# A change to a kernel

A Trainium2 kernel in Tile. Each change is traced through the code before it is run; then its result is given, and at the end why.

## The inputs

From the reference program:

~~~python
D_MODEL = 1024
BATCH = 1
SEQ = 256
DEPTH = 2
D_MIX = D_MODEL
D_CONV = D_MIX // 4
D_POOL = D_MIX // 4
D_ATTN = D_MIX // 2
N_HEADS = 4
HEAD_DIM = D_ATTN // (2 * N_HEADS)
V_DIM = 2 * HEAD_DIM
CONV_WIDTH = 31
POOL_WINDOWS = (2, 4, 8, 16)
N_POOL_GROUPS = len(POOL_WINDOWS)
POOL_GROUP_DIM = D_POOL // N_POOL_GROUPS
D_FF = 256 * ((8 * D_MODEL // 3 + 255) // 256)
D_IN = 2 * D_CONV + D_POOL + 3 * D_ATTN
Q_BLOCK = 128
NORM_EPS = 1e-6
kernel_name = "hybrid_conv_pool_diffattn_encoder"
_drawn_inputs = setup_inputs
def setup_inputs(seed: int = 0) -> dict:
    key = jax.random.key(seed)
    ks = iter(jax.random.split(key, 32))
    def nrm(shape, scale):
        return jax.random.normal(next(ks), shape, jnp.float32) * scale
    def gain(shape):
        return 1.0 + 0.02 * jax.random.normal(next(ks), shape, jnp.float32)
    L = DEPTH
    return {
        "x": nrm((BATCH, SEQ, D_MODEL), 1.0),
        "ffn1_norm": gain((L, D_MODEL)),
        "ffn1_w_gate": nrm((L, D_MODEL, D_FF), D_MODEL ** -0.5),
        "ffn1_w_up": nrm((L, D_MODEL, D_FF), D_MODEL ** -0.5),
        "ffn1_w_down": nrm((L, D_FF, D_MODEL), D_FF ** -0.5),
        "mix_norm": gain((L, D_MODEL)),
        "w_in": nrm((L, D_MODEL, D_IN), D_MODEL ** -0.5),
        "conv_dw": nrm((L, CONV_WIDTH, D_CONV), CONV_WIDTH ** -0.5),
        "conv_dw_bias": nrm((L, D_CONV), 0.02),
        "conv_ln_gain": gain((L, D_CONV)),
        "conv_ln_bias": nrm((L, D_CONV), 0.02),
        "pool_w": nrm((L, N_POOL_GROUPS, POOL_GROUP_DIM, POOL_GROUP_DIM), POOL_GROUP_DIM ** -0.5),
        "pool_scale": 1.0 + 0.1 * jax.random.normal(next(ks), (L, D_POOL), jnp.float32),
        "q_norm": gain((L, HEAD_DIM)),
        "k_norm": gain((L, HEAD_DIM)),
        "lambda_q1": nrm((L, HEAD_DIM), 0.1),
        "lambda_k1": nrm((L, HEAD_DIM), 0.1),
        "lambda_q2": nrm((L, HEAD_DIM), 0.1),
        "lambda_k2": nrm((L, HEAD_DIM), 0.1),
        "attn_subln": gain((L, V_DIM)),
        "w_out": nrm((L, D_MIX, D_MODEL), D_MIX ** -0.5),
        "ffn2_norm": gain((L, D_MODEL)),
        "ffn2_w_gate": nrm((L, D_MODEL, D_FF), D_MODEL ** -0.5),
        "ffn2_w_up": nrm((L, D_MODEL, D_FF), D_MODEL ** -0.5),
        "ffn2_w_down": nrm((L, D_FF, D_MODEL), D_FF ** -0.5),
        "post_norm": gain((L, D_MODEL)),
    }
def setup_inputs(seed=0):
    import zlib
    import numpy as np
    out = dict(_drawn_inputs(seed))
    spreads = {}
    factors = {'ffn1_norm': 3.661,
     'conv_dw_bias': 3.641,
     'conv_ln_gain': 6.276,
     'conv_ln_bias': 6.417,
     'q_norm': 4.612,
     'k_norm': 4.516,
     'attn_subln': 4.428,
     'ffn2_norm': 5.508}
    for name, (base, spread) in spreads.items():
        noise = np.random.default_rng([zlib.crc32(name.encode()), seed]).standard_normal(out[name].shape)
        drawn = base * np.exp(spread * noise) if base else spread * noise
        out[name] = __import__('jax').numpy.asarray(drawn.astype(out[name].dtype))
    for name, factor in factors.items():
        out[name] = (out[name] * factor).astype(out[name].dtype)
    return out
~~~

## The kernel

This version passes the check below. Lines that stand in the diff are not repeated here, as marked.

~~~python
# ... lines 1 to 5 stand in the diff
from concourse._compat import with_exitstack
F32 = mybir.dt.float32
F32R = mybir.dt.float32r
AF = mybir.ActivationFunctionType
ALU = mybir.AluOpType
AX = mybir.AxisListType
P = 128
SEQ = 256
D = 1024
FF = 2816
NFB = FF // P
DEPTH = 2
NH = 4
EPS = 1e-6
CW = 31
PADC = CW // 2
WINDOWS = (2, 4, 8, 16)
PPAD = 8
C_FFN1, C_MIX, C_FFN2, C_POST = 0, 8, 16, 24
C_DW = 32
C_DWB = C_DW + 2 * CW
C_LNG = C_DWB + 2
C_LNB = C_LNG + 2
C_PSC = C_LNB + 2
C_QG = C_PSC + 2
C_KG = C_QG + 1
C_SUB = C_KG + 1
NPAR = C_SUB + 1
PIECES_PER_LAYER = 2 * (NFB + NFB // 2) + 9 + 4
class WeightStream:
    LOOK = 5
    def __init__(self, nc, src, raw_pool, hi_pool, lo_pool):
        self.nc, self.src = nc, src
        self.raw_pool, self.hi_pool, self.lo_pool = raw_pool, hi_pool, lo_pool
        self.n = src.shape[0]
        self.ready = []
    def _issue(self):
        nc, i = self.nc, len(self.ready)
        raw = self.raw_pool.tile([P, 2048], F32, tag="raw", name=f"raw{i}")
        nc.sync.dma_start(raw, self.src[i])
        hi = self.hi_pool.tile([P, 2048], F32R, tag="hi", name=f"whi{i}")
        lo = self.lo_pool.tile([P, 2048], F32R, tag="lo", name=f"wlo{i}")
        for h in range(2):
            s = slice(h * 1024, h * 1024 + 1024)
            nc.scalar.copy(hi[:, s], raw[:, s])
            nc.vector.tensor_sub(lo[:, s], raw[:, s], hi[:, s].bitcast(F32))
        self.ready.append((hi, lo))
    def get(self, i):
        while len(self.ready) < min(self.n, i + self.LOOK):
            self._issue()
        return self.ready[i]
@with_exitstack
def trunk_kernel(
    ctx: ExitStack,
    tc: tile.TileContext,
    x_in: bass.AP,
    weights: bass.AP,
    params: bass.AP,
    pool_w: bass.AP,
    lambdas: bass.AP,
    post_rows: bass.AP,
    consts: bass.AP,
    out: bass.AP,
):
    nc = tc.nc
    cpool = ctx.enter_context(tc.tile_pool(name="cpool", bufs=1))
    rawp = ctx.enter_context(tc.tile_pool(name="rawp", bufs=2))
    hip = ctx.enter_context(tc.tile_pool(name="hip", bufs=5))
    lop = ctx.enter_context(tc.tile_pool(name="lop", bufs=5))
    slab = ctx.enter_context(tc.tile_pool(name="slab", bufs=31))
# ... lines 76 to 87 stand in the diff
        if scale is None:
            nc.scalar.copy(dst_hi, src)
            nc.vector.tensor_sub(dst_lo, src, dst_hi.bitcast(F32))
        else:
            nc.scalar.activation(dst_hi, src, AF.Copy, scale=scale)
            nc.vector.scalar_tensor_tensor(
                out=dst_lo, in0=src, scalar=scale, in1=dst_hi.bitcast(F32),
                op0=ALU.mult, op1=ALU.subtract,
            )
    def mm3(acc, a, b, first, last):
        nc.tensor.matmul(acc, lhsT=a[0], rhs=b[0], start=first, stop=False)
        nc.tensor.matmul(acc, lhsT=a[0], rhs=b[1], start=False, stop=False)
        nc.tensor.matmul(acc, lhsT=a[1], rhs=b[0], start=False, stop=last)
    x = [[cpool.tile([P, 512], F32, tag=f"x{t}{c}", name=f"x{t}{c}") for c in range(2)] for t in range(2)]
    for c in range(2):
        for t in range(2):
            nc.sync.dma_start(x[t][c], x_in[t * P:(t + 1) * P, c * 512:(c + 1) * 512])
    cst = cpool.tile([P, P + NH * 384 + 512], F32, tag="cst", name="cst")
    nc.scalar.dma_start(cst[:, :P], consts[:, :P])
    par = cpool.tile([P, DEPTH * NPAR], F32, tag="par", name="par")
    nc.scalar.dma_start(par, params)
    ident = cst[:, :P]
    def slope_dist(h, t):
        o = P + h * 384 + (1 - t) * P
        return cst[:, o:o + 256]
# ... lines 113 to 120 stand in the diff
    nc.gpsimd.memset(mhalf, -0.5)
    stream = WeightStream(nc, weights, rawp, hip, lop)
    stream.get(0)
    nc.gpsimd.dma_start(cst[:, P:], consts[:, P:])
    lam_in = slab_tile("lam_in", F32)
# ... lines 126 to 149 stand in the diff
            self.xT = [None] * 8
            self.ss = small.tile([P, 2, 2], F32, tag="ss", name=f"{name}_ss")
            if post is not None:
                self.ssg = small.tile([P, 2, 2], F32, tag="ssg", name=f"{name}_ssg")
# ... lines 154 to 160 stand in the diff
                        nc.tensor.transpose(
                            tr[:, j * 256 + t * P:j * 256 + (t + 1) * P], x[t][c][:, k * P:(k + 1) * P], ident)
                for j in range(2):
                    k = c * 4 + kp * 2 + j
                    s = slab_tile(f"{name}_xT{k}")
                    split(s[:, :256], s[:, 256:], tr[:, j * 256:(j + 1) * 256], self.gains[:, k:k + 1])
# ... lines 167 to 196 stand in the diff
                for c in range(2):
                    for t in range(2):
                        nc.vector.tensor_scalar(x[t][c], x[t][c], rp[:, t:t + 1], None, op0=ALU.mult)
    pos = [0]
    def next_piece():
        pos[0] += 1
        return stream.get(pos[0] - 1)
    def ffn(norm, name, on_chunk):
        hT = []
# ... lines 206 to 212 stand in the diff
            for half, ks in order:
                acc = (pg, pu)[half]
                for k in ks:
                    o = half * 1024 + k * P
                    mm3(acc[:, :SEQ], (wh[:, o:o + P], wl[:, o:o + P]), xT[k], k == 0, k == 7)
            if j == 0:
                norm.factor()
                rh = small.tile([P, 2], F32, tag="rh", name=f"{name}_rh")
                nc.vector.tensor_scalar(rh, norm.r, 0.5, None, op0=ALU.mult)
            t = tmp.tile([P, 2, SEQ], F32, tag="gu", name=f"{name}_t{j}", bufs=3)
            nc.vector.tensor_mul(t[:, 0], pg[:, :SEQ], norm.r_bc)
            nc.scalar.activation(t[:, 1], t[:, 0], AF.Silu)
            nc.vector.tensor_mul(t[:, 0], t[:, 1], pu[:, :SEQ])
            s = slab_tile(f"{name}_hT{j}")
            split(s[:, :256], s[:, 256:], t[:, 0])
            hT.append((s[:, :256], s[:, 256:]))
        acc = None
        for i in range(NFB // 2):
            wh, wl = next_piece()
            for half in range(2):
# ... lines 233 to 239 stand in the diff
                        o = (s % 4) * 512
                        h = tuple(v[:, t * P:(t + 1) * P] for v in hT[k])
                        mm3(acc[t], h, (wh[:, o:o + 512], wl[:, o:o + 512]), k == 0, k == NFB - 1)
                if s0 % NFB == NFB - 2:
                    for t in range(2):
                        nc.vector.scalar_tensor_tensor(
                            out=x[t][c], in0=acc[t], scalar=rh[:, t:t + 1], in1=x[t][c],
                            op0=ALU.mult, op1=ALU.add)
                    on_chunk(c)
    def mixer(l, norm, neg_lam, q_gain, sub_gain, on_chunk):
        name = f"mx{l}"
        xT = norm.xT
        yT = [None] * 8
        pw_raw = slab_tile(f"{name}_pwr", F32)[:, :256]
        nc.gpsimd.dma_start(pw_raw, pool_w[:, l * 256:(l + 1) * 256])
        pw = slab_tile(f"{name}_pw")
        split(pw[:, :256], pw[:, 256:], pw_raw)
        def gemm_T(acc, piece, half):
# ... lines 258 to 351 stand in the diff
            if g == 0:
                res = s2
                nc.gpsimd.tensor_tensor(
                    s4[64:, lo_c:hi_c], s2[64:, lo_c - 1:hi_c - 1], s2[64:, lo_c + 1:hi_c + 1], op=ALU.add)
                nc.gpsimd.tensor_copy(s2[64:, lo_c:hi_c], s4[64:, lo_c:hi_c])
            else:
                s8 = slab_tile(f"{name}_s8{g}", F32)[:, :W]
                s16 = slab_tile(f"{name}_s16{g}", F32)[:, :W]
                res = s8
                nc.gpsimd.tensor_tensor(s4[:, 2:W - 1], s2[:, 1:W - 2], s2[:, 3:W], op=ALU.add)
                nc.gpsimd.tensor_tensor(s8[:, 4:W - 3], s4[:, 2:W - 5], s4[:, 6:W - 1], op=ALU.add)
                nc.gpsimd.tensor_tensor(
                    s16[64:, lo_c:hi_c], s8[64:, lo_c - 4:hi_c - 4], s8[64:, lo_c + 4:hi_c + 4], op=ALU.add)
                nc.gpsimd.tensor_copy(s8[64:, lo_c:hi_c], s16[64:, lo_c:hi_c])
# ... lines 366 to 432 stand in the diff
        for g in range(2):
            nc.vector.tensor_sub(cv[g], cv[g], pm[:, :SEQ])
# ... lines 435 to 457 stand in the diff
            for c in range(2):
                for t in range(2):
                    for j in range(2):
                        ki = i * 2 + j
                        o = (j * 2 + c) * 512
                        h = tuple(a[:, t * P:(t + 1) * P] for a in yT[korder[ki]])
                        mm3(acc[t][c], h, (wh[:, o:o + 512], wl[:, o:o + 512]), ki == 0, ki == 7)
        for c in range(2):
            for t in range(2):
                nc.vector.tensor_add(x[t][c], x[t][c], acc[t][c])
            on_chunk(c)
    norm = Norm(pcol(0, C_FFN1, 8), "n0a")
    for c in range(2):
        norm.chunk(c)
    lam_p = slab_tile("lam_p", F32)[:, :256].rearrange("p (a b c) -> p a b c", a=DEPTH, b=2)
    lam_s = cpool.tile([P, DEPTH, 2], F32, tag="lam_s", name="lam_s")
    neg_lam = cpool.tile([P, DEPTH], F32, tag="neg_lam", name="neg_lam")
    derived = cpool.tile([P, DEPTH, 2], F32, tag="derived", name="derived")
    for l in range(DEPTH):
        linit = 0.8 - 0.6 * math.exp(-0.3 * l)
        nc.gpsimd.tensor_tensor(lam_p[:, l], lam_in[:, l, 0:4:2], lam_in[:, l, 1:4:2], op=ALU.mult)
        nc.vector.tensor_reduce(lam_s[:, l], lam_p[:, l], axis=AX.X, op=ALU.add)
        nc.scalar.activation(lam_s[:, l], lam_s[:, l], AF.Exp)
        nc.gpsimd.tensor_tensor(neg_lam[:, l:l + 1], lam_s[:, l, 1:2], lam_s[:, l, 0:1], op=ALU.subtract)
        nc.gpsimd.tensor_scalar(neg_lam[:, l:l + 1], neg_lam[:, l:l + 1], 1.0, -linit, op0=ALU.mult, op1=ALU.add)
        nc.gpsimd.tensor_scalar(derived[:, l, 0:1], pcol(l, C_QG), -0.125, 0.0, op0=ALU.mult, op1=ALU.add)
        nc.gpsimd.tensor_scalar(derived[:, l, 1:2], pcol(l, C_SUB), 1.0 - linit, 0.0, op0=ALU.mult, op1=ALU.add)
    gcomb = cpool.tile([P, 8], F32, tag="gcomb", name="gcomb")
    nc.gpsimd.tensor_tensor(gcomb, pcol(0, C_POST, 8), pcol(1, C_FFN1, 8), op=ALU.mult)
    for l in range(DEPTH):
        nxt = Norm(pcol(l, C_MIX, 8), f"n{l}m")
        ffn(norm, f"f{l}a", nxt.chunk)
        norm, nxt = nxt, Norm(pcol(l, C_FFN2, 8), f"n{l}b")
        post = load_post(l)
        mixer(l, norm, neg_lam[:, l:l + 1], derived[:, l, 0:1], derived[:, l, 1:2], nxt.chunk)
        norm = nxt
        if l + 1 < DEPTH:
            nxt = Norm(gcomb, f"n{l + 1}a", post=post)
            ffn(norm, f"f{l}b", nxt.chunk)
            norm = nxt
            continue
        ss = small.tile([P, 2, 2], F32, tag="ss", name="fin_ss")
# ... lines 500 to 511 stand in the diff
                nc.vector.scalar_tensor_tensor(
                    out=x[t][c], in0=x[t][c], scalar=r[:, t:t + 1], in1=post[:, c * 512:(c + 1) * 512],
# ... lines 514 to 520 stand in the diff
        u = wu.reshape(8, P, NFB, P).transpose(2, 1, 0, 3)
        gu = np.stack([g, u], axis=2).reshape(NFB, P, 2048)
        d = wd.reshape(NFB, P, 2, 512).transpose(2, 0, 1, 3).reshape(NFB // 2, 4, P, 512)
        return [gu, d.transpose(0, 2, 1, 3).reshape(NFB // 2, P, 2048)]
    def blocks(w, cols):
        b = [w[:, c:c + P].reshape(8, P, P).transpose(1, 0, 2).reshape(P, 1024) for c in cols]
        return np.concatenate(b, axis=1)[None]
    def nat(w):
        return w.reshape(2, 4, P, 512).transpose(0, 2, 1, 3).reshape(2, P, 2048)
    parts = []
    for l in range(DEPTH):
# ... lines 532 to 540 stand in the diff
    return np.concatenate(parts, axis=0)
def _pack_params(np, a):
    cols = []
    for l in range(DEPTH):
        for n in ("ffn1_norm", "mix_norm", "ffn2_norm", "post_norm"):
            cols.append(a[n][l].reshape(8, P).T)
        cols.append(a["conv_dw"][l].reshape(CW, 2, P).transpose(2, 1, 0).reshape(P, 2 * CW))
        for n in ("conv_dw_bias", "conv_ln_gain", "conv_ln_bias", "pool_scale"):
            cols.append(a[n][l].reshape(2, P).T)
        for n in ("q_norm", "k_norm"):
            cols.append(np.concatenate([a[n][l], a[n][l]])[:, None])
        cols.append(a["attn_subln"][l][:, None])
    return np.ascontiguousarray(np.concatenate(cols, axis=1))
def _pack_pool(np, a):
    w = np.zeros((P, DEPTH, 2, P), np.float32)
    for l in range(DEPTH):
        for g in range(4):
            o = (g % 2) * 64
            w[o:o + 64, l, g // 2, o:o + 64] = a["pool_w"][l, g]
    return w.reshape(P, DEPTH * 2 * P)
def _consts(np):
    ident = np.eye(P, dtype=np.float32)
    p = np.arange(P)[:, None]
    dist = np.abs(p - np.arange(384)[None, :] + P).astype(np.float32)
    sd = [dist * np.float32(2.0 ** (-8.0 * (h + 1) / NH)) for h in range(NH)]
    t = np.arange(SEQ)
    inv = []
    for g in range(2):
        m = np.zeros((P, SEQ), np.float32)
        for j in range(2):
            w = WINDOWS[g * 2 + j]
            cnt = np.clip(t + w // 2, 0, SEQ) - np.clip(t - w // 2, 0, SEQ)
            m[j * 64:(j + 1) * 64] = (1.0 / cnt).astype(np.float32)
        inv.append(m)
    return np.ascontiguousarray(np.concatenate([ident] + sd + inv, axis=1))
def kernel(**inputs):
    import numpy as np
    import concourse.bacc as bacc
    from concourse.bass_utils import run_bass_kernel_spmd
    a = {k: np.asarray(v) for k, v in inputs.items()}
    arrays = {
        "x": np.ascontiguousarray(a["x"].reshape(SEQ, D)),
        "weights": _pack_weights(np, a),
        "params": _pack_params(np, a),
        "pool_w": _pack_pool(np, a),
        "lambdas": np.ascontiguousarray(
            np.stack([a["lambda_q1"], a["lambda_k1"], a["lambda_q2"], a["lambda_k2"]], axis=1).reshape(-1)),
        "post_rows": np.ascontiguousarray(a["post_norm"]),
        "consts": _consts(np),
    }
    nc = bacc.Bacc("TRN2", target_bir_lowering=False, num_devices=1)
    args = []
    for name, v in arrays.items():
        args.append(nc.dram_tensor(f"in_{name}", v.shape, mybir.dt.from_np(v.dtype), kind="ExternalInput").ap())
    args.append(nc.dram_tensor("out_y", (SEQ, D), F32, kind="ExternalOutput").ap())
    with tile.TileContext(nc) as tc:
        trunk_kernel(tc, *args)
    r = run_bass_kernel_spmd(nc, [{f"in_{k}": v for k, v in arrays.items()}], core_ids=[0])
    return r.results[0]["out_y"].reshape(1, SEQ, D)
~~~

## The check

Each version is built for the chip and then run in the instruction-level simulator with its race detector on. The run must end, and the outputs must be finite and agree with the reference within bounds. A version can fail by a data race, a semaphore race, a deadlock, NaN or inf, wrong values, a read of memory that it has not written, or a refusal by the build. The simulator fills memory that was never written with NaN and refuses most reads of bytes that still belong to an earlier tile. Tile gives a tile its slot at its first write; tiles of one tag take their slots in the order in which the code first writes them, while other ready work may be reordered; a deadlock over slots is found when the kernel is built.

## Change 1, to the kernel above

~~~diff
--- before.py
+++ after.py
@@ -1,5 +1,5 @@
 import math
-from contextlib import ExitStack
+from contextlib import ExitStack, contextmanager
 import concourse.bass as bass
 import concourse.tile as tile
 from concourse import mybir
@@ -76,12 +76,8 @@
     tmp = ctx.enter_context(tc.tile_pool(name="tmp", bufs=2))
     small = ctx.enter_context(tc.tile_pool(name="small", bufs=4))
     ps = ctx.enter_context(tc.tile_pool(name="ps", bufs=2, space=bass.MemoryType.PSUM))
-    def mm_tile(name):
-        return ps.tile([P, 512], F32, tag="mm", bufs=4, name=name)
-    def tr_tile(name):
-        return ps.tile([P, 512], F32, tag="tr", bufs=2, name=name)
-    def mi_tile(name):
-        return ps.tile([P, 512], F32, tag="mi", bufs=2, name=name)
+    def bank(name):
+        return ps.tile([P, 512], F32, tag="bank", bufs=8, name=name)
     def slab_tile(name, dt=F32R):
         return slab.tile([P, 512], dt, tag="s", name=name)
     def split(dst_hi, dst_lo, src, scale=None):
@@ -113,8 +109,12 @@
     inv_cnt = [cst[:, P + NH * 384 + g * 256:P + NH * 384 + (g + 1) * 256] for g in range(2)]
     def pcol(l, c, n=1):
         return par[:, l * NPAR + c:l * NPAR + c + n]
-    ones = cpool.tile([P, P], F32, tag="ones", name="ones")
-    nc.gpsimd.memset(ones, 1.0)
+    mean_v = cpool.tile([P, 2], F32, tag="mean_v", name="mean_v")
+    nc.gpsimd.memset(mean_v, 1.0 / P)
+    half_mean = cpool.tile([P, 2], F32, tag="half_mean", name="half_mean")
+    nc.gpsimd.memset(half_mean, 0.0)
+    for c in range(2):
+        nc.gpsimd.memset(half_mean[c * 64:(c + 1) * 64, c:c + 1], 1.0 / 64.0)
     ones_ln = cpool.tile([P, P], F32, tag="ones_ln", name="ones_ln")
     nc.gpsimd.memset(ones_ln, 1.0 / 256.0)
     mhalf = cpool.tile([P, 32], F32, tag="mhalf", name="mhalf")
@@ -126,24 +126,26 @@
     nc.gpsimd.dma_start(lam_in, lambdas.partition_broadcast(P))
     lam_in = lam_in.rearrange("p (a b c) -> p a b c", a=DEPTH, b=4)
     zpad = [cpool.tile([P, SEQ + 2 * PADC], F32, tag=f"zpad{g}", name=f"zpad{g}") for g in range(2)]
-    upad = [cpool.tile([P, SEQ + 2 * PPAD], F32, tag=f"upad{g}", name=f"upad{g}") for g in range(2)]
+    upad = cpool.tile([P, 2, SEQ + 2 * PPAD], F32, tag="upad", name="upad")
     for z in zpad:
         nc.gpsimd.memset(z, 0.0)
-    for u in upad:
-        nc.gpsimd.memset(u, 0.0)
+    nc.gpsimd.memset(upad, 0.0)
     def load_post(l):
         t = cpool.tile([P, D], F32, tag="post", name=f"post{l}")
         nc.gpsimd.dma_start(t, post_rows[l].partition_broadcast(P))
         return t
     def rsqrt_small(dst, src, n):
         nc.gpsimd.tensor_tensor(dst, src, mhalf[:, :n], op=ALU.pow)
-    def bcast_rows(cols, name):
-        dg = tmp.tile([P, SEQ], F32, tag="diag", name=f"{name}_diag")
-        bc = mi_tile(f"{name}_bc")
+    def bcast_rows(dst, cols):
         for t in range(2):
-            nc.gpsimd.tensor_scalar(dg[:, t * P:(t + 1) * P], ident, cols[t], 0.0, op0=ALU.mult, op1=ALU.add)
-            nc.tensor.matmul(bc[:, t * P:(t + 1) * P], lhsT=ones, rhs=dg[:, t * P:(t + 1) * P], start=True, stop=True)
-        return bc
+            nc.tensor.matmul(dst[:, t * P:(t + 1) * P], lhsT=cols[:, t:t + 1].to_broadcast([P, P]), rhs=ident,
+                             start=True, stop=True)
+    @contextmanager
+    def later(n):
+        p = tc.cur_priority
+        tc.cur_priority = p + n
+        yield
+        tc.cur_priority = p
     class Norm:
         def __init__(self, gains, name, post=None):
             self.gains, self.name, self.post = gains, name, post
@@ -154,7 +156,7 @@
         def chunk(self, c):
             name = self.name
             for kp in range(2):
-                tr = tr_tile(f"{name}_tr{c}{kp}")
+                tr = bank(f"{name}_tr{c}{kp}")
                 for t in range(2):
                     for j in range(2):
                         k = kp * 2 + j
@@ -167,30 +169,29 @@
                     self.xT[k] = (s[:, :256], s[:, 256:])
             for t in range(2):
                 sq = tmp.tile([P, 512], F32, tag="sq", name=f"{name}_sq{c}{t}")
-                nc.scalar.activation(sq, x[t][c], AF.Square, accum_out=self.ss[:, t, c:c + 1])
+                nc.scalar.activation(sq, x[t][c], AF.Square, scale=1.0 / 32.0, accum_out=self.ss[:, t, c:c + 1])
                 if self.post is not None:
                     nc.vector.tensor_mul(x[t][c], x[t][c], self.post[:, c * 512:(c + 1) * 512])
                     sq = tmp.tile([P, 512], F32, tag="sq", name=f"{name}_sqg{c}{t}")
-                    nc.scalar.activation(sq, x[t][c], AF.Square, accum_out=self.ssg[:, t, c:c + 1])
+                    nc.scalar.activation(sq, x[t][c], AF.Square, scale=1.0 / 32.0, accum_out=self.ssg[:, t, c:c + 1])
         def factor(self):
             name = self.name
-            ms = small.tile([P, 2], F32, tag="ms", name=f"{name}_ms")
+            m = small.tile([P, 2], F32, tag="m", name=f"{name}_m")
             r = small.tile([P, 2], F32, tag="r", name=f"{name}_r")
-            nc.vector.tensor_add(ms, self.ss[:, :, 0], self.ss[:, :, 1])
-            nc.vector.tensor_scalar(ms, ms, 1.0 / D, EPS, op0=ALU.mult, op1=ALU.add)
-            rsqrt_small(r, ms, 2)
-            if self.post is not None:
-                rp = r
-                msg = small.tile([P, 2], F32, tag="msg", name=f"{name}_msg")
-                r = small.tile([P, 2], F32, tag="r2", name=f"{name}_r2")
-                nc.vector.tensor_add(msg, self.ssg[:, :, 0], self.ssg[:, :, 1])
-                nc.vector.tensor_mul(msg, msg, rp)
-                nc.vector.tensor_mul(msg, msg, rp)
-                nc.vector.tensor_scalar(msg, msg, 1.0 / D, EPS, op0=ALU.mult, op1=ALU.add)
-                rsqrt_small(r, msg, 2)
-                nc.vector.tensor_mul(r, r, rp)
-            self.r = r
-            bc = bcast_rows([r[:, t:t + 1] for t in range(2)], name)
+            nc.vector.scalar_tensor_tensor(
+                out=m, in0=self.ss[:, :, 0], scalar=EPS, in1=self.ss[:, :, 1], op0=ALU.add, op1=ALU.add)
+            if self.post is None:
+                rsqrt_small(r, m, 2)
+            else:
+                rp = small.tile([P, 2], F32, tag="rp", name=f"{name}_rp")
+                m2 = small.tile([P, 2], F32, tag="m2", name=f"{name}_m2")
+                nc.vector.tensor_add(m2, self.ssg[:, :, 0], self.ssg[:, :, 1])
+                nc.vector.scalar_tensor_tensor(out=m2, in0=m, scalar=EPS, in1=m2, op0=ALU.mult, op1=ALU.add)
+                rsqrt_small(r, m2, 2)
+                rsqrt_small(rp, m, 2)
+            self.r, self.m = r, m
+            bc = bank(f"{name}_bc")
+            bcast_rows(bc, r)
             self.r_bc = cpool.tile([P, SEQ], F32, tag="r_bc", name=f"{name}_rbc", bufs=2)
             nc.scalar.copy(self.r_bc, bc[:, :SEQ])
             if self.post is not None:
@@ -206,7 +207,7 @@
         xT = norm.xT
         for j in range(NFB):
             wh, wl = next_piece()
-            pg, pu = mm_tile(f"{name}_g{j}"), mm_tile(f"{name}_u{j}")
+            pg, pu = bank(f"{name}_g{j}"), bank(f"{name}_u{j}")
             order = [(0, range(8)), (1, range(8))]
             if j == 0:
                 order = [(0, range(4)), (1, range(4)), (0, range(4, 8)), (1, range(4, 8))]
@@ -233,7 +234,7 @@
                 s0 = i * 4 + half * 2
                 c = s0 // NFB
                 if s0 % NFB == 0:
-                    acc = [mm_tile(f"{name}_d{c}{t}") for t in range(2)]
+                    acc = [bank(f"{name}_d{c}{t}") for t in range(2)]
                 for t in range(2):
                     for s in (s0, s0 + 1):
                         k = s % NFB
@@ -258,94 +259,144 @@
             wh, wl = piece
             for k in range(8):
                 o = half * 1024 + k * P
-                mm3(acc[:, :SEQ], (wh[:, o:o + P], wl[:, o:o + P]), xT[k], k == 0, k == 7)
-        def gemm_nat(nm):
-            acc = [mm_tile(f"{name}_{nm}{t}") for t in range(2)]
-            for i in range(2):
-                wh, wl = next_piece()
-                for kk in range(4):
-                    for t in range(2):
-                        k = i * 4 + kk
-                        h = tuple(v[:, t * P:(t + 1) * P] for v in xT[k])
-                        mm3(acc[t], h, (wh[:, kk * 512:(kk + 1) * 512], wl[:, kk * 512:(kk + 1) * 512]), k == 0, k == 7)
-            return acc
+                mm3(acc, (wh[:, o:o + P], wl[:, o:o + P]), xT[k], k == 0, k == 7)
         for g in range(2):
             pc = next_piece()
-            pa, pg = mm_tile(f"{name}_ca{g}"), mm_tile(f"{name}_cg{g}")
-            gemm_T(pa, pc, 0)
-            gemm_T(pg, pc, 1)
+            pa = bank(f"{name}_ca{g}")
+            gemm_T(pa[:, :SEQ], pc, 0)
+            gemm_T(pa[:, SEQ:], pc, 1)
             if g == 0:
                 norm.factor()
-                r = norm.r
-                r2 = small.tile([P, 2], F32, tag="r2d", name=f"{name}_r2d")
-                nc.vector.tensor_mul(r2, r, r)
-                nc.vector.tensor_scalar(r2, r2, 1.0 / 64.0, None, op0=ALU.mult)
+                em = small.tile([P, 2, 4], F32, tag="em", name=f"{name}_em")
+                nc.vector.tensor_scalar(em, norm.m.unsqueeze(2).to_broadcast([P, 2, 4]), EPS, None, op0=ALU.mult)
             t = tmp.tile([P, 2, SEQ], F32, tag="gu", name=f"{name}_ct{g}", bufs=3)
-            nc.vector.tensor_mul(t[:, 0], pg[:, :SEQ], norm.r_bc)
-            nc.scalar.activation(t[:, 0], t[:, 0], AF.Sigmoid)
-            nc.vector.tensor_mul(t[:, 1], pa[:, :SEQ], norm.r_bc)
+            nc.vector.tensor_mul(t, pa.rearrange("p (a b) -> p a b", a=2),
+                                 norm.r_bc.unsqueeze(1).to_broadcast([P, 2, SEQ]))
+            nc.scalar.activation(t[:, 1], t[:, 1], AF.Sigmoid)
             nc.gpsimd.tensor_tensor(zpad[g][:, PADC:PADC + SEQ], t[:, 0], t[:, 1], op=ALU.mult)
         qkT = []
-        for which, nm in enumerate("qk"):
-            acc = gemm_nat(nm)
-            gain = q_gain if which == 0 else pcol(l, C_KG)
-            nat = []
-            for t in range(2):
-                sq = tmp.tile([P, 512], F32, tag="sq", name=f"{name}_{nm}sq{t}")
-                nc.scalar.activation(sq, acc[t], AF.Square)
-                raw = slab_tile(f"{name}_{nm}raw{t}", F32)
-                nc.scalar.copy(raw, acc[t])
-                f = small.tile([P, 8], F32, tag="qkf", name=f"{name}_{nm}f{t}")
-                nc.vector.tensor_reduce(f, sq.rearrange("p (a b) -> p a b", b=64), axis=AX.X, op=ALU.add)
-                nc.vector.tensor_scalar(f, f, r2[:, t:t + 1], EPS, op0=ALU.mult, op1=ALU.add)
-                f2 = small.tile([P, 8], F32, tag="qkf2", name=f"{name}_{nm}g{t}")
-                rsqrt_small(f2, f, 8)
-                nc.vector.tensor_scalar(f2, f2, r[:, t:t + 1], None, op0=ALU.mult)
-                n = slab_tile(f"{name}_{nm}n{t}", F32)
-                nc.gpsimd.tensor_tensor(
-                    n.rearrange("p (a b) -> p a b", b=64), raw.rearrange("p (a b) -> p a b", b=64),
-                    f2.unsqueeze(2).to_broadcast([P, 8, 64]), op=ALU.mult)
-                nat.append(n)
-            hT = []
-            for hp in range(2):
-                tr = tr_tile(f"{name}_{nm}tr{hp}")
+        def qk(h):
+            pc = next_piece()
+            pa = bank(f"{name}_qk{h}")
+            gemm_T(pa[:, :SEQ], pc, 0)
+            gemm_T(pa[:, SEQ:], pc, 1)
+            sq = tmp.tile([P, 512], F32, tag="sq", name=f"{name}_qksq{h}")
+            nc.scalar.activation(sq, pa, AF.Square)
+            n = slab_tile(f"{name}_qkn{h}", F32)
+            nc.scalar.activation(n[:, :SEQ], pa[:, :SEQ], AF.Copy, scale=q_gain)
+            nc.scalar.activation(n[:, SEQ:], pa[:, SEQ:], AF.Copy, scale=pcol(l, C_KG))
+            bc = bank(f"{name}_qkbc{h}")
+            for t in range(2):
+                for w in range(2):
+                    nc.tensor.matmul(bc[:, t * 4 + w * 2:t * 4 + w * 2 + 2],
+                                     lhsT=sq[:, w * SEQ + t * P:w * SEQ + (t + 1) * P], rhs=half_mean,
+                                     start=True, stop=True)
+            f = small.tile([P, 8], F32, tag="qkf", name=f"{name}_qkf{h}")
+            nc.vector.tensor_add(f, bc[:, :8], em.rearrange("p a b -> p (a b)"))
+            rsqrt_small(f, f, 8)
+            fb = slab_tile(f"{name}_qkfb{h}", F32)
+            nc.scalar.copy(fb.rearrange("p (a b) -> p a b", b=64), f.unsqueeze(2).to_broadcast([P, 8, 64]))
+            for t in range(2):
+                for w in range(2):
+                    nc.tensor.matmul(bc[:, w * SEQ + t * P:w * SEQ + (t + 1) * P],
+                                     lhsT=fb[:, (t * 2 + w) * P:(t * 2 + w + 1) * P],
+                                     rhs=ident, start=True, stop=True)
+            nc.vector.tensor_mul(n, n, bc)
+            hi, lo = slab_tile(f"{name}_qkh{h}"), slab_tile(f"{name}_qkl{h}")
+            split(hi, lo, n)
+            qkT.append(((hi[:, :SEQ], lo[:, :SEQ]), (hi[:, SEQ:], lo[:, SEQ:])))
+        attn = {}
+        def softmax(h):
+            qT, kT = qkT[h]
+            aT = [slab_tile(f"{name}_ah{h}"), slab_tile(f"{name}_al{h}")]
+            pT = bank(f"{name}_aT{h}")
+            sm = small.tile([P, 2, 2], F32, tag="sm", name=f"{name}_sm{h}")
+            mx = small.tile([P, 2, 2], F32, tag="mx", name=f"{name}_mx{h}")
+            es = []
+            for t in range(2):
+                sc = bank(f"{name}_sc{h}{t}")
+                e = slab_tile(f"{name}_e{h}{t}", F32).rearrange("p (a b) -> p a b", a=2)
+                es.append(e)
+                for c in range(2):
+                    rows = slice(c * 64, c * 64 + 64)
+                    mm3(sc[:, c * 256:(c + 1) * 256],
+                        tuple(a[rows, t * P:(t + 1) * P] for a in qT),
+                        tuple(a[rows, :] for a in kT), True, True)
+                for c in range(2):
+                    nc.vector.tensor_tensor_reduce(
+                        out=e[:, c], in0=sc[:, c * 256:(c + 1) * 256], in1=slope_dist(h, t), scale=1.0,
+                        scalar=3.0e38, op0=ALU.add, op1=ALU.min, accum_out=mx[:, t, c:c + 1])
+                    nc.scalar.activation(
+                        e[:, c], e[:, c], AF.Exp, bias=mx[:, t, c:c + 1], scale=-1.0, accum_out=sm[:, t, c:c + 1])
+            w = small.tile([P, 2], F32, tag="w1", name=f"{name}_w1{h}")
+            nc.vector.reciprocal(w, sm[:, :, 1])
+            nc.vector.scalar_tensor_tensor(out=w, in0=sm[:, :, 0], scalar=neg_lam, in1=w, op0=ALU.mult, op1=ALU.mult)
+            for t in range(2):
+                e = es[t]
+                nc.vector.scalar_tensor_tensor(
+                    out=e[:, 0], in0=e[:, 1], scalar=w[:, t:t + 1], in1=e[:, 0], op0=ALU.mult, op1=ALU.add)
+                for kt in range(2):
+                    nc.tensor.transpose(
+                        pT[:, kt * 256 + t * P:kt * 256 + (t + 1) * P], e[:, 0, kt * P:(kt + 1) * P], ident)
+            split(aT[0], aT[1], pT)
+            attn[h] = aT, sm
+        def attn_out(h):
+            aT, sm = attn[h]
+            es2 = small.tile([P, 2], F32, tag="es2", name=f"{name}_es2{h}")
+            nc.vector.scalar_tensor_tensor(
+                out=es2, in0=sm[:, :, 0], scalar=EPS, in1=sm[:, :, 0], op0=ALU.mult, op1=ALU.mult)
+            po = bank(f"{name}_o{h}")
+            for kt in range(2):
+                mm3(po[:, :SEQ], tuple(a[:, h * P:(h + 1) * P] for a in v[kt]),
+                    tuple(a[:, kt * 256:(kt + 1) * 256] for a in aT), kt == 0, kt == 1)
+            o = slab_tile(f"{name}_osb{h}", F32).rearrange("p (a b) -> p a b", a=2)
+            nc.scalar.activation(o[:, 0], po[:, :SEQ], AF.Square)
+            nc.scalar.activation(o[:, 1], po[:, :SEQ], AF.Copy, scale=sub_gain)
+            for t in range(2):
+                nc.tensor.matmul(po[:, t * 2:t * 2 + 2], lhsT=o[:, 0, t * P:(t + 1) * P], rhs=mean_v,
+                                 start=True, stop=True)
+            f = small.tile([P, 2], F32, tag="of", name=f"{name}_of{h}")
+            nc.vector.tensor_add(f, po[:, 0:4:2], es2)
+            rsqrt_small(f, f, 2)
+            bcast_rows(po[:, SEQ:], f)
+            nc.vector.tensor_mul(o[:, 0], o[:, 1], po[:, SEQ:])
+            s = slab_tile(f"{name}_ya{h}")
+            split(s[:, :256], s[:, 256:], o[:, 0])
+            yT[4 + h] = (s[:, :256], s[:, 256:])
+        qk(0)
+        qk(1)
+        softmax(0)
+        qk(2)
+        softmax(1)
+        qk(3)
+        softmax(2)
+        acc = [bank(f"{name}_v{t}") for t in range(2)]
+        for i in range(2):
+            wh, wl = next_piece()
+            for kk in range(4):
                 for t in range(2):
-                    for j in range(2):
-                        h = hp * 2 + j
-                        nc.tensor.transpose(
-                            tr[:, j * 256 + t * P:j * 256 + (t + 1) * P], nat[t][:, h * P:(h + 1) * P], ident)
-                for j in range(2):
-                    s = slab_tile(f"{name}_{nm}T{hp * 2 + j}")
-                    split(s[:, :256], s[:, 256:], tr[:, j * 256:(j + 1) * 256], gain)
-                    hT.append((s[:, :256], s[:, 256:]))
-            qkT.append(hT)
-        qT, kT = qkT
-        pc = next_piece()
-        for g in range(2):
-            pp = mm_tile(f"{name}_pp{g}")
-            gemm_T(pp, pc, g)
-            nc.vector.tensor_mul(upad[g][:, PPAD:PPAD + SEQ], pp[:, :SEQ], norm.r_bc)
-        acc = gemm_nat("v")
+                    k = i * 4 + kk
+                    h = tuple(a[:, t * P:(t + 1) * P] for a in xT[k])
+                    mm3(acc[t], h, (wh[:, kk * 512:(kk + 1) * 512], wl[:, kk * 512:(kk + 1) * 512]), k == 0, k == 7)
         v = []
         for t in range(2):
             hi, lo = slab_tile(f"{name}_vh{t}"), slab_tile(f"{name}_vl{t}")
-            split(hi, lo, acc[t], r[:, t:t + 1])
+            split(hi, lo, acc[t], norm.r[:, t:t + 1])
             v.append((hi, lo))
-        cv = []
-        for g in range(2):
-            a = tmp.tile([P, SEQ], F32, tag="cacc", name=f"{name}_cacc{g}")
-            for i in range(CW):
-                w = pcol(l, C_DW + g * CW + i)
-                src = zpad[g][:, i:i + SEQ]
-                if i == 0:
-                    nc.vector.tensor_scalar(a, src, w, pcol(l, C_DWB + g), op0=ALU.mult, op1=ALU.add)
-                else:
-                    nc.vector.scalar_tensor_tensor(out=a, in0=src, scalar=w, in1=a, op0=ALU.mult, op1=ALU.add)
-            cv.append(a)
-        for g in range(2):
-            lo_c, hi_c = PPAD, PPAD + SEQ
-            u = upad[g]
-            W = SEQ + 2 * PPAD
+        softmax(3)
+        for h in range(NH):
+            attn_out(h)
+        pc = next_piece()
+        pp = bank(f"{name}_pp")
+        for g in range(2):
+            gemm_T(pp[:, g * SEQ:(g + 1) * SEQ], pc, g)
+        W = SEQ + 2 * PPAD
+        lo_c, hi_c = PPAD, PPAD + SEQ
+        nc.vector.tensor_mul(upad[:, :, lo_c:hi_c], pp.rearrange("p (a b) -> p a b", a=2),
+                             norm.r_bc.unsqueeze(1).to_broadcast([P, 2, SEQ]))
+        ds = []
+        for g in range(2):
+            u = upad[:, g]
             s2 = slab_tile(f"{name}_s2{g}", F32)[:, :W]
             s4 = slab_tile(f"{name}_s4{g}", F32)[:, :W]
             nc.gpsimd.tensor_tensor(s2[:, 1:W], u[:, 0:W - 1], u[:, 1:W], op=ALU.add)
@@ -366,67 +417,27 @@
             d = slab_tile(f"{name}_pd{g}", F32)[:, :SEQ]
             nc.gpsimd.tensor_tensor(d, res[:, lo_c:hi_c], inv_cnt[g], op=ALU.mult)
             nc.gpsimd.tensor_tensor(d, d, u[:, lo_c:hi_c], op=ALU.subtract)
-            ds = slab_tile(f"{name}_pds{g}")
-            split(ds[:, :256], ds[:, 256:], d)
-            po = mi_tile(f"{name}_po{g}")
-            mm3(po[:, :SEQ], (pw[:, g * P:(g + 1) * P], pw[:, 256 + g * P:256 + (g + 1) * P]), (ds[:, :256], ds[:, 256:]), True, True)
+            q = slab_tile(f"{name}_pds{g}")
+            split(q[:, :256], q[:, 256:], d)
+            ds.append((q[:, :256], q[:, 256:]))
+        for g in range(2):
+            po = bank(f"{name}_po{g}")
+            mm3(po[:, :SEQ], (pw[:, g * P:(g + 1) * P], pw[:, 256 + g * P:256 + (g + 1) * P]), ds[g], True, True)
             s = slab_tile(f"{name}_yp{g}")
             split(s[:, :256], s[:, 256:], po[:, :SEQ], pcol(l, C_PSC + g))
             yT[2 + g] = (s[:, :256], s[:, 256:])
-        for h in range(NH):
-            aT = [slab_tile(f"{name}_ah{h}"), slab_tile(f"{name}_al{h}")]
-            pT = tr_tile(f"{name}_aT{h}")
-            rs = small.tile([P, 2], F32, tag="rs", name=f"{name}_rs{h}")
-            for t in range(2):
-                sc = mi_tile(f"{name}_sc{h}{t}")
-                e = slab_tile(f"{name}_e{h}{t}", F32).rearrange("p (a b) -> p a b", a=2)
-                mx = small.tile([P, 2], F32, tag="mx", name=f"{name}_mx{h}{t}")
-                sm = small.tile([P, 2], F32, tag="sm", name=f"{name}_sm{h}{t}")
-                for c in range(2):
-                    rows = slice(c * 64, c * 64 + 64)
-                    mm3(sc[:, c * 256:(c + 1) * 256],
-                        tuple(a[rows, t * P:(t + 1) * P] for a in qT[h]),
-                        tuple(a[rows, :] for a in kT[h]), True, True)
-                    nc.vector.tensor_tensor_reduce(
-                        out=e[:, c], in0=sc[:, c * 256:(c + 1) * 256], in1=slope_dist(h, t), scale=1.0,
-                        scalar=3.0e38, op0=ALU.add, op1=ALU.min, accum_out=mx[:, c:c + 1])
-                    nc.scalar.activation(
-                        e[:, c], e[:, c], AF.Exp, bias=mx[:, c:c + 1], scale=-1.0, accum_out=sm[:, c:c + 1])
-                rc = small.tile([P, 2], F32, tag="rc", name=f"{name}_rc{h}{t}")
-                nc.vector.reciprocal(rc, sm)
-                nc.vector.tensor_copy(rs[:, t:t + 1], rc[:, 0:1])
-                w = small.tile([P, 1], F32, tag="w1", name=f"{name}_w1{h}{t}")
-                nc.vector.tensor_mul(w, sm[:, 0:1], rc[:, 1:2])
-                nc.vector.tensor_mul(w, w, neg_lam)
-                nc.vector.scalar_tensor_tensor(
-                    out=e[:, 0], in0=e[:, 1], scalar=w, in1=e[:, 0], op0=ALU.mult, op1=ALU.add)
-                for kt in range(2):
-                    nc.tensor.transpose(
-                        pT[:, kt * 256 + t * P:kt * 256 + (t + 1) * P], e[:, 0, kt * P:(kt + 1) * P], ident)
-            split(aT[0], aT[1], pT)
-            po = mi_tile(f"{name}_o{h}")
-            for kt in range(2):
-                mm3(po[:, :SEQ], tuple(a[:, h * P:(h + 1) * P] for a in v[kt]),
-                    tuple(a[:, kt * 256:(kt + 1) * 256] for a in aT), kt == 0, kt == 1)
-            o = slab_tile(f"{name}_osb{h}", F32).rearrange("p (a b) -> p a b", a=2)
-            nc.scalar.activation(o[:, 0], po[:, :SEQ], AF.Square)
-            nc.scalar.activation(o[:, 1], po[:, :SEQ], AF.Copy, scale=sub_gain)
-            pm = mi_tile(f"{name}_om{h}")
-            ms = small.tile([P, 2], F32, tag="oms", name=f"{name}_oms{h}")
-            for t in range(2):
-                nc.tensor.matmul(pm[:, t * 2:t * 2 + 2], lhsT=o[:, 0, t * P:(t + 1) * P], rhs=ones[:, :2], start=True, stop=True)
-            f = small.tile([P, 2], F32, tag="of", name=f"{name}_of{h}")
-            nc.vector.tensor_mul(f, rs, rs)
-            nc.vector.tensor_mul(f, f, pm[:, 0:4:2])
-            nc.vector.tensor_scalar(f, f, 1.0 / P, EPS, op0=ALU.mult, op1=ALU.add)
-            rsqrt_small(ms, f, 2)
-            nc.vector.tensor_mul(ms, ms, rs)
-            bc = bcast_rows([ms[:, t:t + 1] for t in range(2)], f"{name}_o{h}")
-            nc.vector.tensor_mul(o[:, 0], o[:, 1], bc[:, :SEQ])
-            s = slab_tile(f"{name}_ya{h}")
-            split(s[:, :256], s[:, 256:], o[:, 0])
-            yT[4 + h] = (s[:, :256], s[:, 256:])
-        pm = mi_tile(f"{name}_cm")
+        cv = []
+        for g in range(2):
+            a = tmp.tile([P, SEQ], F32, tag="cacc", name=f"{name}_cacc{g}")
+            for i in range(CW):
+                w = pcol(l, C_DW + g * CW + i)
+                src = zpad[g][:, i:i + SEQ]
+                if i == 0:
+                    nc.vector.tensor_scalar(a, src, w, pcol(l, C_DWB + g), op0=ALU.mult, op1=ALU.add)
+                else:
+                    nc.vector.scalar_tensor_tensor(out=a, in0=src, scalar=w, in1=a, op0=ALU.mult, op1=ALU.add)
+            cv.append(a)
+        pm = bank(f"{name}_cm")
         for g in range(2):
             nc.tensor.matmul(pm[:, :SEQ], lhsT=ones_ln, rhs=cv[g], start=g == 0, stop=g == 1)
         sqs = []
@@ -435,23 +446,22 @@
             sq = tmp.tile([P, SEQ], F32, tag="csq", name=f"{name}_csq{g}")
             nc.scalar.activation(sq, cv[g], AF.Square)
             sqs.append(sq)
-        pv = mi_tile(f"{name}_cvar")
+        pv = bank(f"{name}_cvar")
         for t in range(2):
             for g in range(2):
                 nc.tensor.matmul(pv[:, t * 2:t * 2 + 2], lhsT=sqs[g][:, t * P:(t + 1) * P], rhs=ones_ln[:, :2],
                                  start=g == 0, stop=g == 1)
         var = small.tile([P, 2], F32, tag="cv", name=f"{name}_var")
-        rstd = small.tile([P, 2], F32, tag="cr", name=f"{name}_rstd")
-        nc.vector.tensor_scalar(var, pv[:, 0:4:2], 1.0, EPS, op0=ALU.mult, op1=ALU.add)
-        rsqrt_small(rstd, var, 2)
-        bc = bcast_rows([rstd[:, t:t + 1] for t in range(2)], f"{name}_c")
-        for g in range(2):
-            nc.vector.tensor_mul(cv[g], cv[g], bc[:, :SEQ])
+        nc.vector.tensor_scalar(var, pv[:, 0:4:2], EPS, None, op0=ALU.add)
+        rsqrt_small(var, var, 2)
+        bcast_rows(pv, var)
+        for g in range(2):
+            nc.vector.tensor_mul(cv[g], cv[g], pv[:, :SEQ])
             nc.scalar.activation(cv[g], cv[g], AF.Silu, bias=pcol(l, C_LNB + g), scale=pcol(l, C_LNG + g))
             s = slab_tile(f"{name}_yc{g}")
             split(s[:, :256], s[:, 256:], cv[g])
             yT[g] = (s[:, :256], s[:, 256:])
-        acc = [[mm_tile(f"{name}_w{t}{c}") for c in range(2)] for t in range(2)]
+        acc = [[bank(f"{name}_w{t}{c}") for c in range(2)] for t in range(2)]
         korder = WOUT_ORDER
         for i in range(4):
             wh, wl = next_piece()
@@ -500,12 +510,12 @@
         def last_chunk(c):
             for t in range(2):
                 sq = tmp.tile([P, 512], F32, tag="sq", name=f"fin_sq{c}{t}")
-                nc.scalar.activation(sq, x[t][c], AF.Square, accum_out=ss[:, t, c:c + 1])
+                nc.scalar.activation(sq, x[t][c], AF.Square, scale=1.0 / 32.0, accum_out=ss[:, t, c:c + 1])
         ffn(norm, f"f{l}b", last_chunk)
         ms = small.tile([P, 2], F32, tag="ms", name="fin_ms")
         r = small.tile([P, 2], F32, tag="r", name="fin_r")
-        nc.vector.tensor_add(ms, ss[:, :, 0], ss[:, :, 1])
-        nc.vector.tensor_scalar(ms, ms, 1.0 / D, EPS, op0=ALU.mult, op1=ALU.add)
+        nc.vector.scalar_tensor_tensor(
+            out=ms, in0=ss[:, :, 0], scalar=EPS, in1=ss[:, :, 1], op0=ALU.add, op1=ALU.add)
         rsqrt_small(r, ms, 2)
         for t in range(2):
             for c in range(2):
@@ -514,7 +524,7 @@
                     op0=ALU.mult, op1=ALU.mult)
                 (nc.sync if c == 0 else nc.scalar).dma_start(
                     out[t * P:(t + 1) * P, c * 512:(c + 1) * 512], x[t][c])
-WOUT_ORDER = (2, 3, 0, 1, 4, 5, 6, 7)
+WOUT_ORDER = (4, 5, 6, 7, 2, 3, 0, 1)
 def _pack_weights(np, a):
     def ffn(wg, wu, wd):
         g = wg.reshape(8, P, NFB, P).transpose(2, 1, 0, 3)
@@ -532,9 +542,9 @@
         parts += ffn(a["ffn1_w_gate"][l], a["ffn1_w_up"][l], a["ffn1_w_down"][l])
         w = a["w_in"][l]
         parts += [blocks(w, (0, 256)), blocks(w, (128, 384))]
-        parts += [nat(w[:, 768:1280]), nat(w[:, 1280:1792])]
+        parts += [blocks(w, (768 + h * P, 1280 + h * P)) for h in range(NH)]
+        parts += [nat(w[:, 1792:2304])]
         parts += [blocks(w, (512, 640))]
-        parts += [nat(w[:, 1792:2304])]
         wo = a["w_out"][l].reshape(8, P, 2, 512)[list(WOUT_ORDER)]
         parts.append(wo.reshape(4, 2, P, 2, 512).transpose(0, 2, 1, 3, 4).reshape(4, P, 2048))
         parts += ffn(a["ffn2_w_gate"][l], a["ffn2_w_up"][l], a["ffn2_w_down"][l])
~~~

### Trace

1. Hunks in diff order.
- Import: `contextmanager`.
- PSUM: tags `mm`(4), `tr`(2), `mi`(2) become one tag `bank`, `bufs=8`.
- Constants: `ones` removed; `mean_v`, `half_mean` added.
- `upad` becomes one `[P,2,272]` tile; `bcast_rows` takes a broadcast `lhsT`; `later` is added and never called.
- `Norm.chunk`: Square with `scale=1/32`. `factor`: new algebra, tags `m`, `rp`, `m2`.
- `ffn`: accumulators from `bank`.
- `mixer`: conv halves in one bank, `em`, new `qk`, `softmax`, `attn_out`, new order.
- Pool matmuls in a second loop; conv taps moved; `pv` reused.
- Final norm algebra; `WOUT_ORDER`; weight packing.

2. Piece order. Packed: conv 2, qk 4, v 2, pool 1, then 4 of `w_out`: 9+4 as in `PIECES_PER_LAYER`. Consumed: conv g=0,1, `qk(0..3)`, v i=0,1, pool, w_out. Head h takes q columns 768+128h and k columns 1280+128h. `WOUT_ORDER` feeds both packing and `korder`. Consistent.

3. Norm algebra. (x/32)² summed gives mean/1024, so `m` = mean+EPS. With post: r = rp·(msg·rp²+EPS)^-½ = (msg+EPS·m)^-½, which is `m2`. For q/k: (mean64+EPS·m)^-½ matches `em`. Sub-norm: rs·(rs²·mean+EPS)^-½ = (mean+EPS·sm²)^-½, which is `es2`. Conv: `t[:,0]` value, `t[:,1]` gate under Sigmoid. All equal the earlier formulas.

4. Layout in `qk`. `bc` column t*4+w*2+c holds component c's mean for tokens of block t; `em` flattened is t*4+j, matching. `fb` columns (t*2+w)*128+c*64+d hold `f[:, (t*2+w)*2+c]`. With `rhs=ident` the output is `fb` block transposed: partition c*64+d, column token, placed at w*256+t*128, the layout of `n`. `bc[:, :8]` is read by `tensor_add` before the overwrite, since `fb` derives from `f`. All 512 columns are written before `tensor_mul(n, n, bc)`.

5. Written-bits. `pa[:, :SEQ]` finishes its group before `pa[:, SEQ:]` starts. The Trainium skill, PSUM — Partial Sum Buffer, states that a starting matmul clears bits and keeps data, and that matmuls finish in program order, so the first half survives. In `attn_out`, `po[:, 0:4]` is overwritten by matmuls whose `lhsT` is `o[:,0]`; the Copy into `o[:,1]` precedes them in code, a tracked write-after-read. `pv` is likewise read into `var` first.

6. Bank slots. Down projection c=0: `acc` 2 live, `tr` tiles rotate, then 2 more. Gate/up j=0: `pg`, `pu`, `bc`: 3. `softmax`: `pT` plus two `sc`; `pT` is first written after both. Output projection: 4 `acc`, and `tr` tiles freed by their splits: 6. No tile waits on more than 8 live.

7. Slab slots, 31, walked in write order with tiles that must stay live. Mixer entry: `xT` 8 (read until the pool gemm), `pw` 1; `pwr` ends at its split, `lam_in`/`lam_p` end early. Base 9. Is `pw` first written earlier? It is written after `hT` and `xT` in code order; `hT` drains in the down projection without it.
- `qk(0)`: n, fb, hi, lo; peak 13, leaves 11.
- `qk(1)`: peak 15, leaves 13.
- `softmax(0)`: e0, e1 (15), q/k of head 0 freed (13), ah, al (15), e freed: 13.
- `qk(2)` leaves 15; `softmax(1)` 15; `qk(3)` peak 19, leaves 17; `softmax(2)` 17.
- v: +4 = 21; `softmax(3)` peak 23, leaves 21 (9, aT 8, v 4).
- `attn_out(h)`: +o, −2 aT, +ya, −o; after four, v freed: 9+4 = 13.
- Pool: `xT` freed (5), up to 6 tiles per group; w_out holds 8 `yT` plus 8 new `xT`.
Peak is near 23. If slots were reused in rotation, `xT` would be reached within 31 allocations while live (pwr, pw, 16 qk, 16 softmax); Tile allocates from a free pool, and the earlier mixer held `pw` across more than 31 allocations, so that reading falls.

8. Small tags, `bufs=4`. `sm`: four tiles, heads 0..3, each read in `attn_out`: exactly 4 live, no fifth until the next layer. `mx`, `w1`, `qkf`, `es2`, `of`: short lives. `m`: read in `factor` and `em`. `r`: read at the v split; one per norm. Tag `ms` remains only at the end. `tmp` tag `sq`, 2 slots: freed by the mean matmuls. `cacc` 2, `gu` 3 unchanged. No cycle.

9. Row tiles in `softmax`. The matmuls are now `for c in range(2): mm3(sc[:, c*256:(c+1)*256], ...)` with `rows = slice(c*64, c*64+64)`. c=0 uses partitions 0–63 of q/k, c=1 partitions 64–127: different row tiles. Both write all 128 output partitions of the one bank `sc`, columns 0–255 and 256–511. The PSUM page cited above quotes that different row tiles may not access one bank at once, that software must synchronise them, and reports a measured collision.

10. What ordered them before? The old loop put `tensor_tensor_reduce(in0=sc[:, 0:256])` between c=0's and c=1's matmuls. Tile serialises same-bank accesses of two engines within a tile, so c=1's first matmul waited on the vector read, which waited on c=0's last matmul completing. That wait goes with the split loop: both reduces now come after all six matmuls. Two TensorE writes get queue order only, which does not suffice across row tiles. Could other waits separate them? c=1's operands are the same `hi`/`lo` tiles that c=0's three matmuls already waited on, and they write disjoint columns. No printed line puts a completion wait between the third and fourth matmul. First met at layer 0, `softmax(0)`, t=0, and repeated on all 16 (l,h,t) trips.

11. New operands. `lhsT=cols[:, t:t+1].to_broadcast([P, P])` has a zero free step, fp32, in SBUF; the Trainium skill does not say whether a zero-step stationary operand is refused. `nc.scalar.copy` from a broadcast `f` reads SBUF. `tensor_mul(t, pa..., r_bc...)` and `tensor_mul(n, n, bc)` each take one PSUM tensor input. `rsqrt_small(f, f, 8)` is GpSimd on SBUF, in place, same partitions. `half_mean` memsets start at partitions 0 and 64 after a full memset. `split(hi, lo, n)` writes F32R tiles as elsewhere. `mx[:, t, c:c+1]` is written by the reduce before the Exp reads it; `upad` is memset whole. `half_mean` matmuls use K=128, one row tile.

12. Space. `ones` (512 B) leaves, two 8-byte tiles and a few small tags arrive, `diag` (2×1 KiB) leaves. PSUM stays 8 banks.

13. Weighing. Algebra, layout, slots and first writes close. The open build question is the broadcast `lhsT`, which would come first but has no stated rule against it. The fault that follows from printed lines is step 10: back-to-back writes from two row tiles into bank `sc` with no completion wait, present on every schedule. The forecast is a PSUM bank conflict in `softmax(0)`.

Verdict before the run: it fails with a data race (chance of passing: 27 in 100).

### Result

The version failed with a data race.

~~~text
PsumBankConflict: PSUM bank conflict (core 0): PE WRITE(mx0_sc00_2377) and the earlier PE WRITE(mx0_sc00_2377) both use PSUM bank 1, partitions 0-31, and nothing orders them: the earlier instruction is PE instruction #1563 and engine PE is only synchronized with PE instructions through #1556. PSUM collision: two Tensor Engine matmuls from different row tiles (stationary operands at SBUF partitions 0 and 64, tiling mode 64x128) write the same PSUM bank quadrant (partitions 0-127 and 0-127) without ordering. The PE array runs different row tiles of one tiling mode concurrently; on trn2 this is NRT error 1004 (PSUM_COLLISION) at 4 or more fp32 columns per matmul and silently wrong sums at 1-2 columns.
Prior Instruction I-2381 :  PE Matmult out=[dt.float32@mx0_sc00_2377_set:[[512, 128], [1, 256]]] in=[dt.float32r@mx0_qkh0_2287_set+256:[[512, 64], [1, 256]], dt.float32r@mx0_qkl0_2288_set:[[512, 64], [1, 128]]] start_tensor_calc=False stop_tensor_calc=True tile_size=(64, 128) tile_position=(0, 0) 
Current Instruction I-2382 :  PE Matmult out=[dt.float32@mx0_sc00_2377_set+256:[[512, 128], [1, 256]]] in=[dt.float32r@mx0_qkh0_2287_set+33024:[[512, 64], [1, 256]], dt.float32r@mx0_qkh0_2287_set+32768:[[512, 64], [1, 128]]] start_tensor_calc=True stop_tensor_calc=False tile_size=(64, 128) tile_position=(64, 0) 
~~~

## Trying a fix

Steps 9 and 10 found this fault: I-2381 ends the c=0 group at stationary partition 0, and I-2382 starts c=1 at 64, both in `mx0_sc00_2377`. PE is synchronized only through #1556. Separate banks keep the six matmuls together, which restoring the old loop would not.

~~~diff
--- before.py
+++ after.py
@@ -315,15 +315,15 @@
             es = []
             for t in range(2):
-                sc = bank(f"{name}_sc{h}{t}")
+                sc = [bank(f"{name}_sc{h}{t}{c}") for c in range(2)]
                 e = slab_tile(f"{name}_e{h}{t}", F32).rearrange("p (a b) -> p a b", a=2)
                 es.append(e)
                 for c in range(2):
                     rows = slice(c * 64, c * 64 + 64)
-                    mm3(sc[:, c * 256:(c + 1) * 256],
+                    mm3(sc[c][:, :SEQ],
                         tuple(a[rows, t * P:(t + 1) * P] for a in qT),
                         tuple(a[rows, :] for a in kT), True, True)
                 for c in range(2):
                     nc.vector.tensor_tensor_reduce(
-                        out=e[:, c], in0=sc[:, c * 256:(c + 1) * 256], in1=slope_dist(h, t), scale=1.0,
+                        out=e[:, c], in0=sc[c][:, :SEQ], in1=slope_dist(h, t), scale=1.0,
                         scalar=3.0e38, op0=ALU.add, op1=ALU.min, accum_out=mx[:, t, c:c + 1])
                     nc.scalar.activation(
~~~

Each row tile now writes its own live bank, and a reused bank waits for its earlier reader. A head takes four score banks and `pT`; with `pa` and `bc` of a neighbouring `qk` that is seven of eight. Other matmuls use all 128 rows. The remaining risk is a later fault in the reordered mixer or its values, which this stop hid; the algebra in step 3 holds. Chance of passing: 86 in 100.

The patched version passed the check.

The pass confirms that separate banks end the conflict and that no second fault stopped this version; the patched version was not run on a chip. The patch cures the fault: row tiles 0 and 64 no longer share a bank, and no wait was added between them. It gives up packing both components into one bank, so a head takes four score banks for two. Merging the two `c` loops again would also mend it, with more order.

## Why change 1 failed

The rule is in the Trainium skill, PSUM — Partial Sum Buffer: different row tiles of one tiling mode must not write one bank quadrant unsynchronised, even at disjoint columns. By that page the fault would be met on a chip too: error 1004 from 4 fp32 columns per matmul, and these write 256 (not run on a chip).

Before the change, the reduce that read `sc` stood between the two components, and Tile's order between two engines on one bank held c=1 back.

The trace in hindsight. Steps 9 and 10 decided it: they named `sc`, the two row tiles, the lost reduce, and the third and fourth matmul of layer 0, head 0, t=0, which is the reported pair.

Step 3 misstates one fact: "(x/32)² summed gives mean/1024". It gives sum/1024, which is the mean itself; the conclusion `m` = mean+EPS holds.

Step 7's mixer counts recount correctly (21 after v, peak 23 of 31), but it gave no count for the FFN phase, whose allocations are printed. Its "more than 31 allocations" for the earlier `pw` is off by one: exactly 31 tiles are first written after `pw` up to its last read. The 31st, `pds1`, would already take the slot of `pw` under rotation, so that reading still falls.

The build accepted the broadcast `lhsT` doubted in step 11 and found no slot deadlock. The patched version keeps that operand; its behaviour on a chip is not run.

To carry over. When a change regroups matmuls whose operands start at different partitions (here 0 and 64) so that they become neighbours on TensorE, check whether they write the same PSUM tile, and whether a read by another engine that used to stand between them has moved away.
